# A change to a kernel

A Trainium2 kernel in Tile. Each change is traced through the code before it is run; then its result is given, and at the end why.

## The inputs

From the reference program:

~~~python
D_MODEL = 1024
BATCH = 1
SEQ = 512
DEPTH = 1
NSA_HEADS = 8
NSA_KV_GROUPS = 2
HEAD_DIM = 64
Q_PER_KV = NSA_HEADS // NSA_KV_GROUPS
NSA_WIDTH = NSA_HEADS * HEAD_DIM
KV_WIDTH = NSA_KV_GROUPS * HEAD_DIM
CMP_BLOCK = 32
CMP_STRIDE = 16
CMP_HIDDEN = 256
SLC_BLOCK = 64
SLC_TOPK = 16
SLC_QBLOCK = 64
WINDOW = 512
WIN_BLOCK = 128
FORCE_BONUS = 1000.0
SSM_GROUP = 16
SSM_GROUPS = 32
SSM_STATE = 64
SSM_WIDTH = SSM_GROUPS * SSM_GROUP
D_FF = 2816
RMS_EPS = 1e-6
IN_WIDTH = NSA_WIDTH + 6 * KV_WIDTH + 3 * NSA_HEADS + SSM_WIDTH + 2 * D_MODEL
kernel_name = "nsa_s5_gated_macaron_layer"
~~~

The reference program's inputs, by name, type and shape:

~~~text
x: float32 [1, 512, 1024]
ffn1_norm: float32 [1, 1024]
ffn1_w_gate: float32 [1, 1024, 2816]
ffn1_w_up: float32 [1, 1024, 2816]
ffn1_w_down: float32 [1, 2816, 1024]
mix_norm: float32 [1, 1024]
w_in: float32 [1, 1024, 3864]
q_norm: float32 [1, 64]
k_norm_cmp: float32 [1, 64]
k_norm_slc: float32 [1, 64]
k_norm_win: float32 [1, 64]
cmp_pos_k: float32 [1, 32, 64]
cmp_pos_v: float32 [1, 32, 64]
cmp_k_w1: float32 [1, 2048, 256]
cmp_k_w2: float32 [1, 256, 64]
cmp_v_w1: float32 [1, 2048, 256]
cmp_v_w2: float32 [1, 256, 64]
w_nsa_proj: float32 [1, 512, 1024]
ssm_lambda_re: float32 [1, 32, 64]
ssm_lambda_im: float32 [1, 32, 64]
ssm_log_step: float32 [1, 32]
ssm_b_re: float32 [1, 32, 64, 16]
ssm_b_im: float32 [1, 32, 64, 16]
ssm_c_re: float32 [1, 32, 16, 64]
ssm_c_im: float32 [1, 32, 16, 64]
ssm_d: float32 [1, 32, 16]
ssm_glu_w: float32 [1, 512, 2048]
w_out: float32 [1, 1024, 1024]
ffn2_norm: float32 [1, 1024]
ffn2_w_gate: float32 [1, 1024, 2816]
ffn2_w_up: float32 [1, 1024, 2816]
ffn2_w_down: float32 [1, 2816, 1024]
~~~

## The kernel

This version passes the check below. Parts that the changes do not touch are left out, as marked.

~~~python
import math
from contextlib import ExitStack
import numpy as np
import concourse.bass as bass
import concourse.tile as tile
from concourse import mybir
from concourse.masks import make_identity
F32 = mybir.dt.float32
F32R = mybir.dt.float32r
BF16 = mybir.dt.bfloat16
I32 = mybir.dt.int32
AF = mybir.ActivationFunctionType
ALU = mybir.AluOpType
AX = mybir.AxisListType
D = 1024
T = 512
FF = 2816
KD = D // 128
KF = FF // 128
HEADS = 8
NEG = -1e30
EPS = 1e-6
SLAB_W = {"blk": 1024, "tokk": 1024, "tokv": 840, "cmpk": 1024, "cmpv": 1024, "prod": 0, "pair": 4096}
PRI = 2000
NRAW = 5
NW = 3
SPRI = 0
LAG = 2
PVLAG = 3
PADA, PADB, PADC, PADD = 4, 0, 0, 4
EX = (0, 2, 3, 4, 7)
NH = 58
PUMP = (4, 2, 3)
STEP = (1, 3, 2, 3, 4, 3, 4, 2)
WIDE = ("ffn1",)
WARM = 9
CUT = ((0, 256), (256, 512), (512, 1024))
MAGIC = 12582912.0
FF1_CHUNKS = [(0, 6), (6, 12), (12, 17), (17, 22)]
HEAD = 4
PAIR_CHUNKS = [2, 2, 2, 3]
LEAD = "D1"
SEQ = ["2D65D7N43", "26D57N43"] + ["26D57ND43"] * 4 + ["26D57N43", "26D57N43", "26D57D43"]
def fast_steps():
    ends = [HEAD]
    for n in PAIR_CHUNKS:
        ends.append(ends[-1] + 2 * n)
    down = []
    for c, e in enumerate(ends):
        b = ends[c - 1] if c else 0
        down.append([[(c, d, f) for f in (g, g + 1) for d in range(h, h + 4)]
                     for h in range(0, KD, 4) for g in range(b, e, 2)])
    steps = [("plain", f) for f in range(HEAD)]
    queue = down.pop(0)
    left = list(PAIR_CHUNKS)
    for i, seq in enumerate([LEAD] + SEQ):
        for ch in seq:
            if ch == "D":
                steps.append(("down", queue.pop(0)))
            else:
                steps.append(("prod", i if ch == "N" else max(i - 1, 0), "P1" if ch == "N" else "P" + ch))
        if i:
            left[0] -= 1
# ... lines 64 to 68 left out
def fast_plan(p):
    out = []
    for st in fast_steps()[0]:
        if st[0] == "plain":
            f = st[1]
            out += [("blk", [(f"{p}_w_{nm}", k * 128, f * 128) for k in range(KD)]) for nm in ("gate", "up")]
        elif st[0] == "down":
            out.append(("blk", [(f"{p}_w_down", f * 128, d * 128) for _, d, f in st[1]]))
        else:
            out.append(("pair" if st[2] == "P1" else "prod", (p,) + st[1:]))
    return out
O_Q, O_KC, O_VC, O_KS, O_VS, O_KW, O_VW, O_NG, O_U, O_GN, O_GS = (
    0, 512, 640, 768, 896, 1024, 1152, 1280, 1304, 1816, 2840)
def ffn_down_order(c0, c1):
    order = [(d, f) for d in (0, 1) for f in range(c0, c1 - 1)]
    order += [(0, c1 - 1), (1, c1 - 1)]
    order += [(d, f) for d in range(2, KD) for f in range(c0, c1)]
    return order
def ffn_groups(p, c0, c1):
    head = [[0, 1]] if c0 == 0 and p in WIDE else []
    return head + [[f] for f in range(c0 + 2 * len(head), c1)]
def gu_order(fs):
    if len(fs) > 1:
        return [(f, nm, k) for k in range(KD) for f in fs for nm in ("gate", "up")]
    return [(f, nm, k) for f in fs for nm in ("gate", "up") for k in range(KD)]
def ffn_blocks(p, chunks):
    out = []
    for c0, c1 in chunks:
        for fs in ffn_groups(p, c0, c1):
            out += [(f"{p}_w_{nm}", k * 128, f * 128) for f, nm, k in gu_order(fs)]
        out += [(f"{p}_w_down", f * 128, d * 128) for d, f in ffn_down_order(c0, c1)]
    return out
def proj(col):
    return [("w_in", k * 128, col) for k in range(KD)]
def stream_plan():
    plan = []
    def blks(lst):
        assert len(lst) % 8 == 0
        for i in range(0, len(lst), 8):
            plan.append(("blk", lst[i:i + 8]))
    blks(ffn_blocks("ffn1", FF1_CHUNKS))
    cols = {"u": O_U, "kc": O_KC, "vc": O_VC, "q": O_Q, "gs": O_GS, "gn": O_GN}
    for kind in M1_ORDER + FILL:
        if kind[0] in cols:
            blks(proj(cols[kind[0]] + 128 * kind[1]))
        elif kind[0] == "gl":
            m = kind[1]
            blks([("ssm_glu_w", k * 128, D + m * 128) for k in range(4)]
                 + [("ssm_glu_w", k * 128, m * 128) for k in range(4)])
        elif kind[0] in SLAB_W:
            plan.append(kind)
    for m in range(0, KD, 2):
        if m > 2:
            blks(proj(O_GN + 128 * m))
            blks(proj(O_GN + 128 * (m + 1)))
        blks([("w_nsa_proj", k * 128, (m + a) * 128) for a in range(2) for k in range(4)])
    for m in range(KD):
        blks([("w_out", k * 128, m * 128) for k in range(KD)])
    return plan + fast_plan("ffn2")
SM = {}
_o = 0
for _n, _w in (("g1", 8), ("gm", 8), ("g2", 8), ("qn", 1), ("knc", 1), ("kns", 1), ("knw", 1),
               ("posk", 16), ("posv", 16), ("w2k", 256), ("w2v", 128),
               ("lr", 16), ("li", 16), ("ls", 16), ("dd", 16),
               ("br", 256), ("bi", 256), ("cr", 256), ("ci", 256)):
    SM[_n] = (_o, _o + _w)
    _o += _w
SM_W = _o
M1_ORDER = [("u", 0), ("u", 1), ("u", 2), ("u", 3), ("kc", 0), ("tokk", 0), ("S", 0), ("tokk", 1),
            ("cmpk", 0), ("cmpk", 1), ("vc", 0), ("S", 1), ("tokv", 0), ("tokv", 1), ("S", 2), ("cmpk", 2),
            ("tokv", 2), ("q", 0), ("Y", 1), ("kt", 0), ("cmpv", 0), ("cmpk", 3), ("Y", 0), ("cmpv", 1),
            ("q", 1), ("S", 3), ("cmpv", 2), ("ck", 0), ("q", 2), ("Y", 2), ("cmpv", 3), ("cv", 0),
            ("ck", 1), ("q", 3), ("Y", 3)]
FILL = [("gs", 2), ("gs", 1), ("gs", 0), ("gl", 1), ("gs", 3), ("gl", 0), ("gs", 5), ("gl", 2), ("gs", 4),
        ("gl", 4), ("gl", 5), ("gl", 3), ("gs", 6), ("gl", 6), ("gs", 7), ("gn", 3), ("gn", 2), ("gn", 1),
        ("gl", 7), ("gn", 0)]
class Stream:
    def __init__(self, tc, nc, pool, dram, plan):
        self.nc, self.pool, self.dram, self.plan, self.tc = nc, pool, dram, plan, tc
        self.off = []
        o = 0
        for kind, _ in plan:
            self.off.append(o)
            o += SLAB_W[kind] * 128
        self.raw, self.hi, self.lo = {}, {}, {}
        self.pairs, self.big = {}, None
        self.nload = self.nsplit = 0
        self.cur = -1
        self.pos = 8
    def load(self, upto, first=None):
        while self.nload <= min(upto, len(self.plan) - 1):
            i = self.nload
            if self.plan[i][0] in ("prod", "pair"):
                self.nload += 1
                continue
            w = SLAB_W[self.plan[i][0]]
            t = self.pool.tile([128, 1024], F32, name="wraw", tag="wraw", bufs=NRAW)
            src = self.dram[self.off[i]:self.off[i] + 128 * w].rearrange("(p c) -> p c", p=128)
            for c in self.cuts(i, w):
                (first or self.nc.sync).dma_start(t[:, c], src[:, c])
                first = None
            self.raw[i] = t
            self.nload += 1
    def cuts(self, i, w):
        return [slice(a, b) for a, b in CUT] if i == 0 else [slice(0, w)]
    def split(self, upto, between=None):
        nc = self.nc
        while self.nsplit <= min(upto, len(self.plan) - 1):
# ... lines 177 to 180 left out
            if kind in ("prod", "pair"):
                hi = self.pool.tile([128, 1024], F32R, name="whi", tag="whi", bufs=NW)
                lo = self.pool.tile([128, 1024], F32R, name="wlo", tag="wlo", bufs=NW)
# ... lines 184 to 187 left out
            elif kind not in ("cmpk", "cmpv"):
                hi = self.pool.tile([128, 1024], F32R, name="whi", tag="whi", bufs=NW)
                lo = self.pool.tile([128, 1024], F32R, name="wlo", tag="wlo", bufs=NW)
# ... lines 191 to 200 left out
        at = [j for j, e in enumerate(self.plan) if e[0] == "pair" and e[1][:2] == (p, i)]
        if not at or (p, i) in self.pairs:
# ... lines 203 to 213 left out
    def operand(self, p, i, nm):
# ... lines 215 to 218 left out
        if nm == "P6":
            add(a11, a11, a21)
        elif nm == "P7":
            add(a12, a12, a11)
            add(a11, a11, a22, ALU.subtract)
        elif nm == "P3":
            del self.pairs[p, i]
        return {"P1": a11, "P2": a12, "P6": a11, "P5": a21, "P7": a11, "P4": a22, "P3": a12}[nm]
    def slab(self, kind):
        for s in (self.cur,):
            self.hi.pop(s, None)
            self.lo.pop(s, None)
            self.raw.pop(s, None)
        self.cur += 1
        s = self.cur
        assert self.plan[s][0] == kind, (self.plan[s][0], kind)
        with self.tc.high_priority(offset=SPRI if s else 0):
            self.split(s + NW - 1)
        self.load(s + NRAW)
        return self.hi.get(s), self.lo.get(s), self.raw.get(s)
    def blk(self):
        if self.pos == 8:
            self.hl = self.slab("blk")
            self.pos = 0
        c = slice(self.pos * 128, (self.pos + 1) * 128)
        self.pos += 1
        return self.hl[0][:, c], self.hl[1][:, c]
def build(ctx, tc, xT_in, wstream, small_in, out):
    nc = tc.nc
    DU, DQ, DX = nc.sync, nc.sync, nc.sync
    V, S, G, PE = nc.vector, nc.scalar, nc.gpsimd, nc.tensor
    ctx.enter_context(tc.manual_schedule(engines={mybir.EngineType.PE}))
    cp = ctx.enter_context(tc.tile_pool(name="const", bufs=1))
    wp = ctx.enter_context(tc.tile_pool(name="wts", bufs=1))
    hp = ctx.enter_context(tc.tile_pool(name="heap", bufs=1))
    pp = ctx.enter_context(tc.tile_pool(name="psum", bufs=1, space=bass.MemoryType.PSUM))
    dp = ctx.enter_context(tc.tile_pool(name="dram", bufs=1, space=bass.MemoryType.DRAM))
    def H(name, dt=F32):
        return hp.tile([128, 512], dt, name=name, tag="h", bufs=NH)
    def B8(name, dt=F32):
        return hp.tile([128, 2048], dt, name=name, tag="b", bufs=4)
    def PS(name="ps"):
        return pp.tile([128, 512], F32, name=name, tag="ps", bufs=8)
# ... lines 262 to 266 left out
    sm = cp.tile([128, SM_W], F32, name="sm")
# ... lines 268 to 276 left out
    def smc(n, a=0, b=None):
        s, e = SM[n]
        return sm[:, s + a:(s + b if b is not None else e)]
    ident = cp.tile([128, 128], F32, name="ident")
    make_identity(nc, ident)
    ones = cp.tile([128, 128], F32, name="ones")
    G.memset(ones, 1.0)
    bd2 = cp.tile([128, 2], F32, name="bd2")
# ... lines 285 to 287 left out
    causal = cp.tile([128, 512], F32, name="causal")
# ... lines 289 to 291 left out
    cneg = cp.tile([128, 4, 32], F32, name="cneg")
# ... lines 293 to 295 left out
    c01 = cp.tile([128, 4, 32], F32, name="c01")
# ... lines 297 to 299 left out
    def rsqrt(src, scale, n, name, eps=EPS):
        w = cp.tile([128, 4, n], F32, name=name)
        x, y, u, v = (w[:, i, :] for i in range(4))
        V.tensor_scalar(x, src, scale, eps, op0=ALU.mult, op1=ALU.add)
        V.tensor_scalar(y.bitcast(I32), x.bitcast(I32), -0.5, 1597463007.0, op0=ALU.mult, op1=ALU.add)
        for _ in range(3):
            V.scalar_tensor_tensor(u, y, -0.5, x, op0=ALU.mult, op1=ALU.mult)
            V.tensor_tensor(v, u, y, op=ALU.mult)
            V.scalar_tensor_tensor(y, v, 1.5, y, op0=ALU.add, op1=ALU.mult)
        return y
    def mm3(ps, w, xh, xl, start, stop):
        hi, lo = w
        PE.matmul(ps, hi, xh, start=start, stop=False)
        PE.matmul(ps, lo, xh, start=False, stop=False)
        PE.matmul(ps, hi, xl, start=False, stop=stop)
    def feed(d, x, gain, xgh, xgl):
        h, l = H("xgh", F32R), H("xgl", F32R)
        S.activation(h, x, AF.Copy, scale=gain)
        V.scalar_tensor_tensor(l, x, gain, h, op0=ALU.mult, op1=ALU.subtract)
        xgh[d], xgl[d] = h, l
    class Norm:
        def __init__(self, nm):
            self.nm, self.acc = nm, None
        def add(self, x):
            if self.acc is None:
                self.acc = H("nacc")
                S.activation(self.acc, x, AF.Square)
            else:
                sq = H("nsq")
                S.activation(sq, x, AF.Square)
                (V if self.nm == "1" else G).tensor_tensor(self.acc, self.acc, sq, op=ALU.add)
        def a(self):
            ps = PS("nps")
            for t in range(4):
                PE.matmul(ps[:, t:t + 1], self.acc[:, t * 128:(t + 1) * 128], ones[:, 0:1],
                          start=True, stop=True)
            self.r = rsqrt(ps[:, 0:4], 1.0 / D, 4, f"nr_{self.nm}")
            self.acc = None
            dg = H("ndg")
            V.tensor_tensor(dg.rearrange("p (a b) -> p a b", a=4),
                            ident[:, None, :].to_broadcast([128, 4, 128]),
                            self.r[:, :, None].to_broadcast([128, 4, 128]), op=ALU.mult)
            self.dg = dg
        def b(self):
            ps = PS("nps2")
            PE.matmul(ps, ones, self.dg, start=True, stop=True)
            R = H("R")
            S.activation(R, ps, AF.Copy)
            self.dg = None
            self.R = R
    def ffn(p, chunks, xgh, xgl, norm, xT, nxt, tick, tock, wide=False):
        held = []
        def finish(f, pair, act):
            g = H("g")
            V.tensor_tensor(g, pair["gate"], norm.R, op=ALU.mult)
            th = H("th")
            S.activation(th, g, AF.Tanh, scale=0.5)
            u = H("u")
            V.tensor_tensor(u, pair["up"], norm.R, op=ALU.mult)
            V.scalar_tensor_tensor(g, th, 1.0, g, op0=ALU.add, op1=ALU.mult)
            V.tensor_tensor(u, g, u, op=ALU.mult)
            if wide and f < 8:
                if f % 4 == 0:
                    wt[0] = B8("ahb", F32R), B8("alb", F32R)
                ah, al = (x[:, (f % 4) * 512:(f % 4) * 512 + 512] for x in wt[0])
            else:
                ah, al = H("ah", F32R), H("al", F32R)
            S.activation(ah, u, AF.Copy)
# ... lines 368 to 370 left out
        for ci, (c0, c1) in enumerate(chunks):
            act = {}
            for fs in ffn_groups(p, c0, c1):
                pairs = {f: {nm: PS("gu") for nm in ("gate", "up")} for f in fs}
                for i, (f, nm, k) in enumerate(gu_order(fs)):
                    mm3(pairs[f][nm], ws.blk(), xgh[k], xgl[k], k == 0, k == KD - 1)
                    if i == KD - 1 and held:
                        norm.b()
                        while held:
                            finish(*held.pop(0))
                if fs[0] == 0:
                    norm.a()
                    held = [(f, pairs[f], act) for f in fs]
                else:
                    for f in fs:
                        finish(f, pairs[f], act)
                for f in fs:
                    tick()
                pairs = None
# ... lines 390 to 396 left out
            for d, f in ffn_down_order(c0, c1):
# ... lines 398 to 401 left out
                if left[d] == 0:
                    ps = pss.pop(d)
                    if last:
                        nxt(d, ps)
                    else:
                        V.scalar_tensor_tensor(xT[d], ps, 0.25, xT[d], op0=ALU.mult, op1=ALU.add)
                    tock(ci)
    def fast_ffn(p, gname, x, norm, xgh, xgl, home, nxt):
        steps, ends = fast_steps()
        X = {}
# ... lines 412 to 416 left out
        def cut(q, k, nms):
            h, l = H("xqh", F32R), H("xql", F32R)
            S.activation(h, q, AF.Copy)
            V.tensor_tensor(l, q, h, op=ALU.subtract)
            for nm, c in zip(nms, (a, b)):
                X[nm, k] = h[:, c], l[:, c]
        def side1():
            for k in range(4):
                for j in (k, k + 4):
                    xn[j] = H("xn")
                    V.scalar_tensor_tensor(xn[j], x[j], smc(gname, j, j + 1), norm.R, op0=ALU.mult, op1=ALU.mult)
                    x[j] = None
                hl = H("xqhl", F32R)
                S.activation(hl[:, a], xn[k][:, a], AF.Copy)
                V.tensor_tensor(hl[:, b], xn[k][:, a], hl[:, a], op=ALU.subtract)
                X["P1", k] = hl[:, a], hl[:, b]
                cut(xn[k + 4], k, ("P2", "P3"))
        def side2():
            for k in range(4):
                q = tt[k] = H("xt")
                V.tensor_tensor(q[:, a], xn[k][:, a], xn[k][:, b], op=ALU.subtract)
                V.scalar_tensor_tensor(q[:, b], q[:, a], -1.0, xn[k + 4][:, b], op0=ALU.mult, op1=ALU.subtract)
                cut(q, k, ("P5", "P6"))
        def side3():
            for k in range(4):
                q = H("xt")
                V.tensor_tensor(q[:, a], xn[k + 4][:, b], xn[k][:, b], op=ALU.subtract)
                V.scalar_tensor_tensor(q[:, b], tt.pop(k)[:, b], -1.0, xn[k + 4][:, a],
                                       op0=ALU.mult, op1=ALU.subtract)
                xn[k] = xn[k + 4] = None
                cut(q, k, ("P7", "P4"))
        def parts(f, u):
            ah, al = H("ah", F32R), H("al", F32R)
            S.activation(ah, u, AF.Copy)
            V.tensor_tensor(al, u, ah, op=ALU.subtract)
            act[f] = (ah, al)
        def plain_end(f, ps):
            g = H("g")
            V.tensor_tensor(g, ps["gate"], norm.R, op=ALU.mult)
            th = H("th")
            S.activation(th, g, AF.Tanh, scale=0.5)
            u = H("u")
            V.tensor_tensor(u, ps["up"], norm.R, op=ALU.mult)
            V.scalar_tensor_tensor(g, th, 1.0, g, op0=ALU.add, op1=ALU.mult)
            V.tensor_tensor(u, g, u, op=ALU.mult)
            parts(f, u)
        def quarter(f, half, c):
            if f not in ut:
                ut[f] = H("u")
            th = H("th")
            S.activation(th[:, 0:256], c[:, 0:256], AF.Tanh, scale=0.5)
            V.scalar_tensor_tensor(th[:, 0:256], th[:, 0:256], 1.0, c[:, 0:256], op0=ALU.add, op1=ALU.mult)
            V.tensor_tensor(ut[f][:, 256 * half:256 * half + 256], th[:, 0:256], c[:, 256:512], op=ALU.mult)
        def product(i, nm):
# ... lines 471 to 474 left out
            ps = bank[i, bk]
            hi, lo, _ = ws.slab("pair" if nm == "P1" else "prod")
            last = nm in ("P4", "P2", "P3")
            n = 0
# ... lines 479 to 492 left out
            if nm == "P2":
# ... lines 494 to 496 left out
                quarter(f0, 0, c)
            elif nm == "P7":
                c = H("mc")
                V.scalar_tensor_tensor(c, bank[i, "C"], -1.0, cq.pop((i, "P7")), op0=ALU.mult, op1=ALU.subtract)
                quarter(f0 + 1, 1, c)
            elif nm == "P4":
                c = H("mc")
                S.activation(c, ps, AF.Copy, scale=-1.0)
                del bank[i, bk]
                quarter(f0 + 1, 0, c)
                parts(f0 + 1, ut.pop(f0 + 1))
            elif nm == "P3":
                c = H("mc")
                V.tensor_tensor(c, ps, cq.pop((i, "P6")), op=ALU.add)
# ... lines 511 to 534 left out
        held = None
# ... lines 536 to 569 left out
    s5d = {(nme, t): dp.tile([128, 512], F32, name=f"s5{nme}{t}") for nme in ("vr", "vi", "er", "ei") for t in range(4)}
    def s5_fetch(t):
        for nme in ("vr", "vi", "er", "ei"):
            x = H(nme)
            nc.sync.dma_start(x, s5d[nme, t])
            s5[nme][t] = x
# ... lines 576 to 578 left out
        V.tensor_scalar(n, r, 1.4426950408889634, MAGIC, op0=ALU.mult, op1=ALU.add)
        yield
        V.tensor_scalar(n, n, MAGIC, None, op0=ALU.subtract)
# ... lines 582 to 589 left out
        V.scalar_tensor_tensor(p, p, 1.0, r, op0=ALU.add, op1=ALU.mult)
        V.tensor_scalar(p, p, 1.0, None, op0=ALU.add)
        yield
        V.tensor_scalar(q, n, 0.5, -0.25, op0=ALU.mult, op1=ALU.add)
        V.tensor_scalar(q, q, MAGIC, None, op0=ALU.add)
        V.tensor_scalar(q, q, MAGIC, None, op0=ALU.subtract)
        yield
        V.tensor_tensor(n, n, q, op=ALU.subtract)
# ... lines 598 to 602 left out
    def floor2(o, x):
        V.tensor_scalar(o, x, 0.5, -0.25, op0=ALU.mult, op1=ALU.add)
        V.tensor_scalar(o, o, MAGIC, None, op0=ALU.add)
        V.tensor_scalar(o, o, MAGIC, None, op0=ALU.subtract)
    def s5_prep():
        A = H("s5a")
# ... lines 609 to 612 left out
        V.tensor_tensor(a[2], lr, step, op=ALU.mult)
# ... lines 614 to 623 left out
        V.tensor_scalar(n, n, MAGIC, None, op0=ALU.subtract)
# ... lines 625 to 633 left out
        V.tensor_tensor(z, r, r, op=ALU.mult)
# ... lines 635 to 638 left out
        V.scalar_tensor_tensor(s, p, 1.0, r, op0=ALU.add, op1=ALU.mult)
# ... lines 640 to 643 left out
        V.tensor_scalar(c, p, 1.0, None, op0=ALU.add)
# ... lines 645 to 653 left out
        V.tensor_tensor(e1, o, c, op=ALU.mult)
        V.tensor_tensor(e2, n, s, op=ALU.mult)
        V.tensor_tensor(e1, e1, e2, op=ALU.add)
        V.tensor_tensor(sinw, e1, z, op=ALU.mult)
        yield
        V.tensor_tensor(e1, n, c, op=ALU.mult)
        V.tensor_tensor(e2, o, s, op=ALU.mult)
        V.tensor_tensor(e1, e1, e2, op=ALU.subtract)
        V.tensor_tensor(cosw, e1, z, op=ALU.mult)
# ... lines 663 to 667 left out
        def cmul(orr, oi, xr, xi, yr, yi):
            V.tensor_tensor(a[4], xr, yr, op=ALU.mult)
            V.tensor_tensor(a[5], xi, yi, op=ALU.mult)
            V.tensor_tensor(orr, a[4], a[5], op=ALU.subtract)
            V.tensor_tensor(a[4], xr, yi, op=ALU.mult)
            V.tensor_tensor(a[5], xi, yr, op=ALU.mult)
            V.tensor_tensor(oi, a[4], a[5], op=ALU.add)
# ... lines 675 to 679 left out
        rho = cp.tile([128, 16], F32, name="rho")
        V.tensor_tensor(a[4], mag, mag, op=ALU.mult)
        V.tensor_tensor(rho, a[4], a[4], op=ALU.mult)
# ... lines 683 to 685 left out
        V.tensor_scalar(am, pr[1], 1.0, None, op0=ALU.subtract)
        V.tensor_tensor(a[4], lr, lr, op=ALU.mult)
        V.tensor_tensor(a[5], li, li, op=ALU.mult)
        V.tensor_tensor(den, a[4], a[5], op=ALU.add)
        V.reciprocal(den, den)
        yield
        V.tensor_tensor(a[4], am, lr, op=ALU.mult)
        V.tensor_tensor(a[5], pi[1], li, op=ALU.mult)
        V.tensor_tensor(a[4], a[4], a[5], op=ALU.add)
        V.tensor_tensor(kr, a[4], den, op=ALU.mult)
        yield
        V.tensor_tensor(a[4], pi[1], lr, op=ALU.mult)
        V.tensor_tensor(a[5], am, li, op=ALU.mult)
        V.tensor_tensor(a[4], a[4], a[5], op=ALU.subtract)
        V.tensor_tensor(ki, a[4], den, op=ALU.mult)
# ... lines 701 to 704 left out
        W = [B8("wre"), B8("wim")]
# ... lines 706 to 708 left out
        t1, t2 = H("s5t1"), H("s5t2")
# ... lines 710 to 744 left out
        for hf in range(2):
# ... lines 746 to 764 left out
            for T4 in (2 * hf, 2 * hf + 1):
                X = [H("xr"), H("xi")]
# ... lines 767 to 832 left out
    def pump(n):
        with tc.high_priority(offset=-PRI):
            for _ in range(n):
                next(gen, None)
# ... lines 837 to 844 left out
    with tc.manual_schedule(engines={mybir.EngineType.Activation, mybir.EngineType.DVE}):
# ... lines 846 to 857 left out
        gk = cp.tile([128, 3], F32, name="gk")
# ... lines 859 to 862 left out
    spill = dp.tile([KD, 128, 512], F32, name="xspill")
    def after1(d, ps):
        x = xT[d]
        V.scalar_tensor_tensor(x, ps, 0.25, x, op0=ALU.mult, op1=ALU.add)
        feed(d, x, smc("gm", d, d + 1), xmh, xml)
        nm.add(x)
        DX.dma_start(spill[d], x)
        xT[d] = None
    ffn("ffn1", FF1_CHUNKS, xgh, xgl, n1, xT, after1, lambda: pump(PUMP[0]),
        lambda ci: pump(PUMP[1 if ci == 0 else 2]))
    for _ in gen:
        pass
    def gelu2(ps, n):
        y, w = H("ge1"), H("ge2")
        S.activation(y[:, :n], ps, AF.Square)
        V.tensor_scalar(w[:, :n], y[:, :n], 0.044715, 1.0, op0=ALU.mult, op1=ALU.add)
        V.tensor_tensor(w[:, :n], ps, w[:, :n], op=ALU.mult)
        S.activation(y[:, :n], w[:, :n], AF.Tanh, scale=math.sqrt(2.0 / math.pi))
        V.scalar_tensor_tensor(y[:, :n], y[:, :n], 1.0, ps, op0=ALU.add, op1=ALU.mult)
        return y[:, :n]
    Sst = {}
    ud = [dp.tile([128, 512], F32, name=f"ud{t}") for t in range(4)]
    gd = [[dp.tile([128, 512], F32, name=f"gd{t}{x}") for x in range(2)] for t in range(4)]
    Up = [None] * 4
    def mm_proj(ps):
        for k in range(KD):
            mm3(ps, ws.blk(), xmh[k], xml[k], k == 0, k == KD - 1)
    def u_evac(t, ps):
        u = H("u5")
        V.tensor_tensor(u.rearrange("p (a j) -> p j a", a=4), ps.rearrange("p (j a) -> p j a", a=4),
                        nm.R.rearrange("p (j a) -> p j a", a=4), op=ALU.mult)
        DU.dma_start(ud[t], u)
        up = H("up")
        src = ud[t].rearrange("(q c) (a j) -> a c q j", q=4, a=4)
        for a_ in range(4):
            DU.dma_start(up[32 * a_:32 * a_ + 32].rearrange("p (q j) -> p q j", q=4), src[a_])
        Up[t] = up
    upend = []
    s5_fetch(0)
    for t in range(4):
        ps = PS("pu")
        mm_proj(ps)
        upend.append(ps)
        if t == 0:
# ... lines 907 to 914 left out
    R = nm.R
    r = nm.r
    rx = cp.tile([128, 3, 4], F32, name="rx")
    V.tensor_tensor(rx[:, 0], r, r, op=ALU.mult)
    V.tensor_scalar(rx[:, 1], r, 0.5, None, op0=ALU.mult)
    def cmp_evac(ps):
        e = H("kce")
        ev = e.rearrange("p (g s) -> p g s", g=2)
        pv = ps.rearrange("p (s a) -> p a s", a=2)
        rv = R.rearrange("p (s a) -> p a s", a=2)
        for g in range(2):
            h = slice(64 * g, 64 * g + 64)
            for a_ in range(2):
                V.tensor_tensor(ev[64 * a_:64 * a_ + 64, g, :], pv[h, a_, :], rv[h, a_, :], op=ALU.mult)
        return e
    def cmp_blocks(e, pos):
        bq = []
        ev = e.rearrange("p (g s q) -> p q g s", g=2, q=8)
        for hf in range(2):
            b = H("bq")
            G.tensor_tensor(b[:, :496].rearrange("p (q g i) -> p q g i", q=8, g=2),
                            ev[:, :, :, hf:hf + 31],
                            smc(pos, 8 * hf, 8 * hf + 8)[:, :, None, None].to_broadcast([128, 8, 2, 31]),
                            op=ALU.add)
            bq.append(b)
        return bq
    blkc = {}
    def cmp_proj(nme):
        ps = PS("pc")
        mm_proj(ps)
        blkc[nme] = cmp_blocks(cmp_evac(ps), {"kc": "posk", "vc": "posv"}[nme])
    def s5_state(t):
# ... lines 947 to 959 left out
        V.tensor_tensor(m[0], pv[0], er, op=ALU.mult)
        V.tensor_tensor(m[1], pv[1], ei, op=ALU.mult)
        V.tensor_tensor(m[2], pv[0], ei, op=ALU.mult)
        V.tensor_tensor(m[3], pv[1], er, op=ALU.mult)
# ... lines 964 to 974 left out
        V.tensor_tensor(p0, sr, er, op=ALU.mult)
        V.tensor_tensor(p1, si, ei, op=ALU.mult)
        V.tensor_tensor(p2, si, er, op=ALU.mult)
        V.tensor_tensor(p3, sr, ei, op=ALU.mult)
# ... lines 979 to 987 left out
    def s5_out(t):
        ps = PS("s5y")
# ... lines 990 to 997 left out
        g = gelu2(ps, 512)
        gh, gl = H("gh", F32R), H("gl", F32R)
        S.activation(gh, g, AF.Copy)
        V.tensor_tensor(gl, g, gh, op=ALU.subtract)
        for x, (tl, lst) in enumerate(((gh, gT[0]), (gl, gT[1]))):
            DU.dma_start(gd[t][x], tl.bitcast(F32))
            o = H("gT", F32R)
# ... lines 1005 to 1023 left out
    def tok_k_end():
        kraw = [H("kraw0"), H("kraw1")]
        ksum = cp.tile([128, 4, 4], F32, name="ksum")
# ... lines 1027 to 1048 left out
    gate = cp.tile([128, 4, 24], F32, name="gate")
    def tok_v(s_):
        if s_ == 0:
            st_["pv"] = [PS("pv") for _ in range(4)]
        pvt = st_["pv"]
        hi, lo, _ = ws.slab("tokv")
        for kk in range(3 if s_ < 2 else 2):
            k = 3 * s_ + kk
            c = slice(kk * 280, (kk + 1) * 280)
# ... lines 1058 to 1062 left out
    def tok_v_end():
        pvt = st_.pop("pv")
        for t in range(4):
            for b in range(2):
                v4 = V2[b][t // 2].rearrange("p (t g c) -> p t g c", t=2, g=2)[:, t % 2]
                src = pvt[t][:, b * 128:(b + 1) * 128].rearrange("p (g d) -> p g d", g=2)
                S.activation(v4[:, :, 0:64], src, AF.Copy, scale=r[:, t:t + 1])
                V.scalar_tensor_tensor(v4[:, :, 64:128], src, r[:, t:t + 1], v4[:, :, 0:64],
                                       op0=ALU.mult, op1=ALU.subtract)
            S.activation(gate[:, t, :], pvt[t][:, 256:280], AF.Tanh, scale=rx[:, 1, t:t + 1])
        V.tensor_scalar(gate, gate, 0.5, 0.5, op0=ALU.mult, op1=ALU.add)
    K2 = []
    def k_turn():
        kd = st_.pop("kd")
        for i in range(4):
            ps = PS("kt")
            for t in range(4):
                PE.transpose(ps[:, t * 128:(t + 1) * 128], kd[t][:, i * 128:(i + 1) * 128], ident)
            k2, tmp = H("k2", F32R), H("k2t", F32R)
            gcol = gk[:, i // 2:i // 2 + 1]
            S.activation(k2[0:64], ps[0:64], AF.Copy, scale=gcol[0:64])
            S.activation(tmp[64:128], ps[64:128], AF.Copy, scale=gcol[64:128])
            V.scalar_tensor_tensor(k2[64:128], ps[64:128], gcol[64:128], tmp[64:128],
                                   op0=ALU.mult, op1=ALU.subtract)
            K2.append(k2)
    VC = H("VC", F32R)
# ... lines 1089 to 1102 left out
    def cmp_k_end():
        hk = st_.pop("cmpk")
        ps = PS("kc")
        for hf in range(2):
            PE.matmul(ps[:, 0:62], smc("w2k", hf * 128, hf * 128 + 128), hk[:, hf * 62:hf * 62 + 62],
                      start=hf == 0, stop=hf == 1)
        kcs = H("kcs")
        S.activation(kcs[:, 0:62], ps[:, 0:62], AF.Square)
        st_["kc"] = ps, kcs
    def cmp_k_norm():
        ps, kcs = st_.pop("kc")
# ... lines 1114 to 1121 left out
        tv = tmp[:, 0:62].rearrange("p (g i) -> p g i", g=2)
        S.activation(k2v[0:64], kv3[0:64], AF.Copy, scale=gk[0:64, 2:3])
        S.activation(tv[64:128], kv3[64:128], AF.Copy, scale=gk[64:128, 2:3])
        V.scalar_tensor_tensor(k2v[64:128], kv3[64:128], gk[64:128, 2:3], tv[64:128],
                               op0=ALU.mult, op1=ALU.subtract)
# ... lines 1127 to 1130 left out
    def cmp_v_mid():
        hv = st_.pop("cmpv")
        hrep = H("hrep")
        V.memset(hrep, 0.0)
        hrv = hrep.rearrange("p (f g r i) -> p f g r i", f=2, g=2, r=4)
        for hf in range(2):
            V.tensor_copy(hrv[:, hf, :, :, 0:31],
                          hv[:, hf * 62:hf * 62 + 62].rearrange("p (g i) -> p g i", g=2)[:, :, None, :]
                          .to_broadcast([128, 2, 4, 31]))
        st_["hrep"] = hrep
    def cmp_v_end():
        hrep = st_.pop("hrep")
        ps = PS("vc")
        for g in range(2):
            for hf in range(2):
                PE.matmul(ps[:, g * 64:g * 64 + 64], hrep[:, hf * 256 + g * 128:hf * 256 + g * 128 + 128],
                          smc("w2v", hf * 64, hf * 64 + 64), start=hf == 0, stop=hf == 1)
        vcv = VC[:, 0:256].rearrange("p (g c) -> p g c", g=2)
        psv = ps[:, 0:128].rearrange("p (g d) -> p g d", g=2)
        S.activation(vcv[:, :, 0:64], psv, AF.Copy, scale=0.5)
        V.scalar_tensor_tensor(vcv[:, :, 64:128], psv, 0.5, vcv[:, :, 0:64], op0=ALU.mult, op1=ALU.subtract)
    Qh, Ql = [None] * HEADS, [None] * HEADS
    qsq = {}
    def q_tile(t):
        ps = PS("pq")
        mm_proj(ps)
        qsq[t] = H("qsq")
        S.activation(qsq[t], ps, AF.Square)
        for e in range(2):
            hd = 2 * t + e
            a_, b = slice(64 * e, 64 * e + 64), slice(64 - 64 * e, 128 - 64 * e)
            Qh[hd], Ql[hd] = H("qh", F32R), H("ql", F32R)
            S.activation(Qh[hd][a_], ps[a_], AF.Copy)
            V.tensor_tensor(Ql[hd][a_], ps[a_], Qh[hd][a_], op=ALU.subtract)
            for x in (Qh[hd], Ql[hd]):
                DQ.dma_start(x[b].bitcast(F32), x[a_].bitcast(F32))
    qs = cp.tile([128, 4, 8], F32, name="qs")
    def q_scale():
        pq2 = st_.pop("pq2")
        V.tensor_tensor(qs, pq2[:, 0:32].rearrange("p (a b) -> p a b", a=4),
                        rx[:, 0, :, None].to_broadcast([128, 4, 8]), op=ALU.mult)
        qy = rsqrt(qs.rearrange("p a b -> p (a b)"), 1.0 / 64, 32, "qn_")
        V.scalar_tensor_tensor(qs, qy.rearrange("p (a b) -> p a b", a=4), 0.125,
                               r[:, :, None].to_broadcast([128, 4, 8]), op0=ALU.mult, op1=ALU.mult)
    def q_sums(t):
        if t == 0:
            st_["pq2"] = PS("pq2")
        sq = qsq.pop(t)
        for tt in range(4):
            PE.matmul(st_["pq2"][:, tt * 8 + 2 * t:tt * 8 + 2 * t + 2], sq[:, tt * 128:(tt + 1) * 128], bd2,
                      start=True, stop=True)
    for kind, i in M1_ORDER[4:]:
        if kind in ("kc", "vc"):
            cmp_proj(kind)
        elif kind == "S":
            s5_state(i)
        elif kind == "Y":
            s5_out(i)
        elif kind == "tokk":
            tok_k(i)
            if i == 1:
                tok_k_end()
        elif kind == "tokv":
            tok_v(i)
            if i == 2:
                tok_v_end()
        elif kind == "kt":
            k_turn()
        elif kind in ("cmpk", "cmpv"):
            cmp_hidden(kind, i, blkc["kc" if kind == "cmpk" else "vc"])
            if i == 3:
                del blkc["kc" if kind == "cmpk" else "vc"]
        elif kind == "q":
            q_tile(i)
            if i:
                q_sums(i - 1)
        elif kind == "ck":
            (cmp_k_end, cmp_k_norm)[i]()
        elif kind == "cv":
            cmp_v_mid()
    s5.clear()
    ms = [None] * KD
    tg, tn = {}, {}
    def filler():
        for kind, m in FILL:
            if kind == "gl":
                pv, pg = PS("fv"), PS("fg")
                for ps in (pg, pv):
                    for k in range(4):
                        mm3(ps, ws.blk(), gT[0][k], gT[1][k], k == 0, k == 3)
                        yield
                t1 = H("ft1")
                S.activation(t1, pg, AF.Tanh, scale=0.25)
                a_ = H("fa")
                V.scalar_tensor_tensor(a_.rearrange("p (j a) -> p a j", a=4),
                                       t1.rearrange("p (a j) -> p a j", a=4), 1.0,
                                       pv.rearrange("p (a j) -> p a j", a=4), op0=ALU.add, op1=ALU.mult)
                V.scalar_tensor_tensor(a_, tg.pop(m), 1.0, a_, op0=ALU.add, op1=ALU.mult)
                ms[m] = a_
            else:
                px = PS("fx")
                for k in range(KD):
                    mm3(px, ws.blk(), xmh[k], xml[k], k == 0, k == KD - 1)
                    yield
                t1 = H("fs")
                V.tensor_tensor(t1, px, R, op=ALU.mult)
                S.activation(t1, t1, AF.Tanh, scale=0.5)
                (tg if kind == "gs" else tn)[m] = t1
    fill = filler()
    def pad(n):
        for _ in range(n):
            next(fill, None)
    PTc = [None, None]
    csc = {}
    def c_scores(g):
        ps = PS("cs")
        for hh in range(4):
            PE.matmul(ps, k2z[g][:, hh * 128:hh * 128 + 128], Qh[4 * g + hh], start=hh == 0, stop=False)
            PE.matmul(ps, k2z[g][:, hh * 128:hh * 128 + 128], Ql[4 * g + hh], start=False, stop=hh == 3)
        sc = H("csc")
        S.activation(sc, ps, AF.Copy)
        csc[g] = sc
    def c_soft(g):
        ps = PS("cs2")
        for t in range(4):
            PE.transpose(ps[:, t * 128:(t + 1) * 128], csc[g][:, t * 128:(t + 1) * 128], ident)
        sc = H("csc")
        csc[g] = sc
        v4 = lambda x: x.rearrange("p (t h c) -> p t h c", t=4, h=4)
        b4 = [128, 4, 4, 32]
        V.tensor_tensor(v4(sc), v4(ps), cneg[:, :, None, :].to_broadcast(b4), op=ALU.add)
        cm = cp.tile([128, 3, 4, 4], F32, name=f"cm{g}")
        V.tensor_reduce(cm[:, 0], v4(sc), axis=AX.X, op=ALU.max)
        qg = qs[:, :, 4 * g:4 * g + 4]
        V.tensor_tensor(v4(sc), v4(sc), qg[:, :, :, None].to_broadcast(b4), op=ALU.mult)
        V.tensor_tensor(cm[:, 0], cm[:, 0], qg, op=ALU.mult)
        V.tensor_tensor(v4(sc), v4(sc), cm[:, 0, :, :, None].to_broadcast(b4), op=ALU.subtract)
        S.activation(sc, sc, AF.Exp)
# ... lines 1269 to 1275 left out
    def c_turn(g):
        sc = csc.pop(g)
        ps = PS("ct")
        for t in range(4):
            PE.transpose(ps[:, t * 128:(t + 1) * 128], sc[:, t * 128:(t + 1) * 128], ident)
        h, l = H("pch", F32R), H("pcl", F32R)
        S.activation(h, ps, AF.Copy)
        V.tensor_tensor(l, ps, h, op=ALU.subtract)
        PTc[g] = (h, l)
    oh, ol = [None] * 4, [None] * 4
    att = {}
    def scores(hd, b, t):
        g, n = hd // 4, (t + 1) * 128
        ps = PS("sc")
# ... lines 1290 to 1293 left out
        w = cp.tile([128, 8], F32, name="aw", tag="aw", bufs=8)
# ... lines 1295 to 1298 left out
        V.tensor_scalar(w[:, 1:2], w[:, 0:1], qc, -1.0, op0=ALU.mult, op1=ALU.mult)
        S.activation(p[:, :n], p[:, :n], AF.Exp, bias=w[:, 1:2], scale=qc, accum_out=w[:, 2:3])
        V.reciprocal(w[:, 3:4], w[:, 2:3])
        V.tensor_scalar(p[:, :n], p[:, :n], w[:, 3:4], gate[:, t, 8 * (b + 1) + hd:8 * (b + 1) + hd + 1],
                        op0=ALU.mult, op1=ALU.mult)
        att[hd, b, t] = p
    PT = {}
    def turn(hd, b, t):
        p, n = att.pop((hd, b, t)), (t + 1) * 128
        if t == 0:
            PT[hd, b] = (B8("pth", F32R), B8("ptl", F32R))
        h, l = (x.rearrange("p (k q) -> p k q", k=4)[:, 0:t + 1, t * 128:n] for x in PT[hd, b])
        ps = PS("pt")
        for k in range(t + 1):
            PE.transpose(ps[:, k * 128:(k + 1) * 128], p[:, k * 128:(k + 1) * 128], ident)
        pv = ps[:, :n].rearrange("p (k q) -> p k q", k=t + 1)
        S.activation(h, pv, AF.Copy)
        V.tensor_tensor(l, pv, h, op=ALU.subtract)
    po = {}
    of = {}
# ... lines 1319 to 1327 left out
        ps = po[hd]
# ... lines 1329 to 1354 left out
    c_scores(0)
    pad(PADD)
    c_scores(1)
    pad(PADC)
    pend = []
    for i in range(len(units) + LAG + PVLAG):
        if i < len(units):
            scores(*units[i])
        pad(STEP[min(i, 7)] if i < len(units) else 4)
        if i in extra:
            extra[i]()
        if LAG <= i < len(units) + LAG:
            u = units[i - LAG]
            turn(*u)
            if u[2] == 3:
                pend.append((i + PVLAG - 1, u))
        while pend and pend[0][0] <= i:
            u = pend.pop(0)[1]
            weigh(u[0], u[1])
    for _ in fill:
        pass
    for _, u in pend:
        weigh(u[0], u[1])
    gT = K2 = V2 = VC = PTc = k2z = None
    mh, ml = [None] * KD, [None] * KD
    for m in range(0, KD, 2):
        if m > 2:
            for a_ in range(2):
                ps = PS("gn")
                mm_proj(ps)
                t1 = H("gt")
                V.tensor_tensor(t1, ps, R, op=ALU.mult)
                S.activation(t1, t1, AF.Tanh, scale=0.5)
                tn[m + a_] = t1
        for a_ in range(2):
            ps = PS("ns")
            for k in range(4):
                mm3(ps, ws.blk(), oh[k], ol[k], k == 0, k == 3)
            t1 = tn.pop(m + a_)
            V.scalar_tensor_tensor(t1, t1, 1.0, ps, op0=ALU.add, op1=ALU.mult)
            V.scalar_tensor_tensor(t1, ms[m + a_], 0.25, t1, op0=ALU.mult, op1=ALU.add)
            ms[m + a_] = None
            h, l = H("mh", F32R), H("ml", F32R)
            S.activation(h, t1, AF.Copy)
            V.tensor_tensor(l, t1, h, op=ALU.subtract)
            mh[m + a_], ml[m + a_] = h, l
    xgh, xgl = [None] * KD, [None] * KD
    n2 = Norm("2")
    home = dp.tile([KD, 128, 512], F32, name="xhome")
    for m in range(KD):
        x = H("x2")
        nc.sync.dma_start(x, spill[m])
        xT[m] = x
    for m in range(KD):
        ps = PS("wo")
        for k in range(KD):
            mm3(ps, ws.blk(), mh[k], ml[k], k == 0, k == KD - 1)
        x = xT[m]
        V.scalar_tensor_tensor(x, ps, 0.5, x, op0=ALU.mult, op1=ALU.add)
        if m % 4 == 0:
            wide = B8("xglb", F32R)
        h, l = H("xgh", F32R), wide[:, (m % 4) * 512:(m % 4) * 512 + 512]
        S.activation(h, x, AF.Copy, scale=smc("g2", m, m + 1))
        V.scalar_tensor_tensor(l, x, smc("g2", m, m + 1), h, op0=ALU.mult, op1=ALU.subtract)
        xgh[m], xgl[m] = h, l
# ... lines 1420 to 1422 left out
    def after2(d, ps, x):
        V.scalar_tensor_tensor(x, ps, 0.25, x, op0=ALU.mult, op1=ALU.add)
        nc.sync.dma_start(out[d * 128:(d + 1) * 128, :], x)
    fast_ffn("ffn2", "g2", xT, n2, xgh, xgl, home, after2)
def pack(inp):
    A = {k: np.asarray(v) for k, v in inp.items()}
    W = {k: A[k][0] for k in ("ffn1_w_gate", "ffn1_w_up", "ffn1_w_down", "w_in", "w_nsa_proj",
                              "ssm_glu_w", "w_out", "ffn2_w_gate", "ffn2_w_up", "ffn2_w_down")}
    wi = W["w_in"]
    tokk = np.concatenate([wi[:, O_KS:O_KS + 128], wi[:, O_KW:O_KW + 128]], 1).reshape(8, 128, 256)
    tokv = np.concatenate([wi[:, O_VS:O_VS + 128], wi[:, O_VW:O_VW + 128], wi[:, O_NG:O_NG + 24]],
                          1).reshape(8, 128, 280)
    tokv = np.concatenate([tokv, np.zeros((1, 128, 280), tokv.dtype)], 0)
    def cmpw(w):
        return w.reshape(16, 2, 64, 256).transpose(1, 2, 0, 3).reshape(128, 16 * 256)
    cw = {"cmpk": cmpw(A["cmp_k_w1"][0]), "cmpv": cmpw(A["cmp_v_w1"][0])}
    parts = []
    for kind, v in stream_plan():
        if kind == "blk":
            s = np.stack([W[n][r:r + 128, c:c + 128] for n, r, c in v], 1)
        elif kind == "prod":
            continue
        elif kind == "pair":
            p, i, _ = v
            for f in (HEAD + 2 * i, HEAD + 2 * i + 1):
# ... lines 1448 to 1450 left out
            continue
        elif kind == "tokk":
            s = tokk[v * 4:v * 4 + 4].transpose(1, 0, 2)
        elif kind == "tokv":
            s = tokv[v * 3:v * 3 + 3].transpose(1, 0, 2)
        else:
            s = cw[kind][:, v * 1024:(v + 1) * 1024]
        parts.append(np.ascontiguousarray(s).reshape(-1))
    wstream = np.concatenate(parts)
    def col(v):
        return v.reshape(8, 128).T
    def dup(v):
        return np.concatenate([v, v])[:, None]
    def pos(p):
        return p.reshape(16, 2, 64).transpose(1, 2, 0).reshape(128, 16)
    def gp(v):
        return v.reshape(16, 128).T
# ... lines 1468 to 1484 left out
def kernel(**inputs):
    import concourse.bacc as bacc
    from concourse.bass_utils import run_bass_kernel_spmd
    nc = bacc.Bacc("TRN2", target_bir_lowering=False, num_devices=1)
    arrays = pack(inputs)
    aps = [nc.dram_tensor(n, a.shape, F32, kind="ExternalInput").ap() for n, a in arrays.items()]
    out = nc.dram_tensor("outT", (D, T), F32, kind="ExternalOutput").ap()
    with tile.TileContext(nc) as tc, ExitStack() as ctx:
        build(ctx, tc, *aps, out)
    r = run_bass_kernel_spmd(nc, [arrays], core_ids=[0])
    return np.ascontiguousarray(r.results[0]["outT"].T)[None]
~~~

## The check

Each version is built for the chip and then run in the instruction-level simulator with its race detector on. The run must end, and the outputs must be finite and agree with the reference within bounds. A version can fail by a data race, a semaphore race, a deadlock, NaN or inf, wrong values, a read of memory that it has not written, or a refusal by the build. The simulator fills memory that was never written with NaN and refuses most reads of bytes that still belong to an earlier tile. Tile gives a tile its slot at its first write; tiles of one tag take their slots in the order in which the code first writes them, while other ready work may be reordered; a deadlock over slots is found when the kernel is built.

## Change 1, to the kernel above

~~~diff
--- before.py
+++ after.py
@@ -22,14 +22,14 @@
 EPS = 1e-6
 SLAB_W = {"blk": 1024, "tokk": 1024, "tokv": 840, "cmpk": 1024, "cmpv": 1024, "prod": 0, "pair": 4096}
 PRI = 2000
-NRAW = 5
+NRAW = 7
 NW = 3
 SPRI = 0
 LAG = 2
 PVLAG = 3
 PADA, PADB, PADC, PADD = 4, 0, 0, 4
 EX = (0, 2, 3, 4, 7)
-NH = 58
+NH = 54
 PUMP = (4, 2, 3)
 STEP = (1, 3, 2, 3, 4, 3, 4, 2)
 WIDE = ("ffn1",)
~~~

### Trace

1. Hunk 1, first line: `NRAW = 5` becomes 7. It sets `bufs=NRAW` of tag "wraw" ([128, 1024] F32) and the reach of `self.load(s + NRAW)`. Hunk 1, second line: `NH = 58` becomes 54. It sets `bufs=NH` of tag "h", the [128, 512] tiles that `H(...)` makes. No PSUM bank, shape or index is altered.

2. Does the space still fit? A wraw slot is 1024*4 = 4096 bytes per partition, so two more cost 8192. An "h" slot is 512*4 = 2048, so four fewer give back 8192. The net is 0 bytes, and the pools total what they did.

3. Does the deeper prefetch read or overwrite a wrong slab? At slab 0, `self.split(s + NW - 1)` asks for splits up to entry 2 and `self.load(s + NRAW)` extends the loads to plan entry 7. Eight tiles on seven slots means entry 7 takes entry 0's slot, and the split of 0 is already issued. In a middle trip s, entry s+7 can reuse the slot of s. Before, s+5 could reuse the slot of s, so the distance equals the slot count in both. At the end `min(upto, len(self.plan) - 1)` stops the loop, and "prod" and "pair" are skipped. Tile orders the slot reuse by the tile's accessors.

4. Can the queue jam? For a "cmpk" slab the raw tile is read directly, and the load of s+7 is written before those reads. That load waits at most for reads of slab s, whose data is already loaded, so nothing behind it on `nc.sync` is needed for those reads. How `fetch` takes its tiles for a pair is left out; no finding rests on it.

5. How many "h" tiles must live together around the start of attention? Printed lines give these. `xmh` and `xml`: 8+8 = 16, needed by `mm3(px, ws.blk(), xmh[k], xml[k], ...)` and later by `mm_proj`. `R`: 1. `gT`: 2*4 = 8, needed by the "gl" fillers. `Qh`, `Ql`: 16, from `H("qh", F32R), H("ql", F32R)`. `K2`: 4. `VC`: 1. That is 46 with allocation visible.

6. What else is held? `hrep = H("hrep")` is kept in `st_` from "cv" until `cmp_v_end`, which the order list does not call and which first writes `VC` only after reading `hrep`: 47 at most. `V2[b][t // 2]` views 2*2*128 = 512 columns, two per branch, 4 tiles, and `k2z[g]` is sliced by 128 to 512 columns, 2 tiles. Their allocations are left out, but the widths match "h": 53 at most if they are there. `qsq[3]` adds one until `q_sums(3)`.

7. Run `s5_out(3)`, the last entry of `M1_ORDER`, after `("q", 3)`. With gT at 6 the standing set is at most 53 - 2 + 1 = 52. Then `g` from `gelu2` is 1, `gh, gl` are 2: 55 at most. The `o = H("gT", F32R)` tiles follow. If each tile is freed right after its last accessor, the peak falls to about 54; otherwise it is up to 57. The old 58 covers both; 54 is at best exact.

8. Run on into attention. `c_scores(0)` writes `sc = H("csc")`: at most 53 + 1 = 54. `c_scores(1)` writes another: 55. Can a slot come free first? csc[0] is read by the transposes in `c_soft(0)`, which is called later, and on PE the order is the written one (`manual_schedule`). Those matmuls are after `c_scores(1)`. hrep is freed only by `cmp_v_end`, whose call is not printed before this point. The K, Q and xm tiles wait for scores and fillers, all later.

9. Does pressure keep growing? `scores` leaves `p` in `att` until `turn`, LAG = 2 trips later, so three are pending. The fillers add `fs` tiles through `tg` until "gl" consumes them. All ask after step 8 with 54 slots. First writes follow code order within a tag, so a blocked request cannot be overtaken by one that would lead to a release.

10. Could the four lost slots show as wrong data instead? A slot is reassigned only after its releases, so shortage shows as waiting, not as stale bytes.

11. Weighing: the wraw half closes and bytes balance. The heap half takes four slots from a set that counts to about 55 with tiles pinned by later work. The forecast is a slot deadlock found at build; the doubt is the unseen V2, k2z and release points.

Verdict before the run: it deadlocks (chance of passing: 27 in 100).

### Result

The version deadlocked.

~~~text
DeadlockException: Deadlock detected!
Tile whi_5058 (needed by I-5060, InstActivation from kernel.py::193) is waiting for a slot of tag 'whi' (without tag= or offset=, a tile's tag is its name) of pool 'wts' (bufs=3); all of that tag's slots are held by whi_4745, whi_4844, whi_4947.
Tile wraw_5287 (needed by I-5288, InstDMACopy from kernel.py::168) is waiting for a slot of tag 'wraw' (without tag= or offset=, a tile's tag is its name) of pool 'wts' (bufs=7); all of that tag's slots are held by wraw_4555, wraw_4639, wraw_4749, wraw_4848, wraw_4951, wraw_5062, wraw_5173.
Tile pcl_4890 (needed by I-4892, InstTensorTensor from kernel.py::1283) is waiting for a slot of tag 'h' of pool 'heap' (bufs=54); all of that tag's slots are held by R_3387, VC_3491, fs_4631, fs_4741, fs_4839, gT_4091, gT_4097, gT_4199, gT_4205, gT_4399, gT_4405, gT_4539, gT_4545, k2_4107, k2_4117, k2_4127, k2_4137, pch_4793, pch_4889, pcl_4794, qh_4060, qh_4253, qh_4259, qh_4358, qh_4364, qh_4498, qh_4504, ql_4061, ql_4254, ql_4260, ql_4359, ql_4365, ql_4499, ql_4505, v2_3486, v2_3487, v2_3488, v2_3489, xgh_3047, xgh_3073, xgh_3107, xgh_3147, xgh_3187, xgh_3220, xgh_3251, xgh_3276, xgl_3048, [cut]
If the tiles on a line above must be live at the same time, raise bufs= for their tag or give some of them another tag.
  line 1492, in kernel: with tile.TileContext(nc) as tc, ExitStack() as ctx:
~~~

## Trying a fix

Steps 8 and 9 point at this fault: `NH = 54` is too small in attention. The request stuck is `pcl_4890` in `c_turn(1)`; tag "h" (bufs=54) holds `pch`/`pcl` tiles, seven `qh`, seven `ql` and three `fs` tiles from early fillers, with the list cut inside `xgl`.

~~~diff
--- before.py
+++ after.py
@@ -23,14 +23,14 @@
 SLAB_W = {"blk": 1024, "tokk": 1024, "tokv": 840, "cmpk": 1024, "cmpv": 1024, "prod": 0, "pair": 4096}
 PRI = 2000
-NRAW = 7
+NRAW = 6
 NW = 3
 SPRI = 0
 LAG = 2
 PVLAG = 3
-PADA, PADB, PADC, PADD = 4, 0, 0, 4
+PADA, PADB, PADC, PADD = 4, 0, 0, 0
 EX = (0, 2, 3, 4, 7)
-NH = 54
+NH = 56
 PUMP = (4, 2, 3)
-STEP = (1, 3, 2, 3, 4, 3, 4, 2)
+STEP = (0, 0, 0, 0, 0, 0, 0, 1)
 WIDE = ("ffn1",)
 WARM = 9
~~~

One extra raw slot costs 4096 bytes and two fewer heap slots return them, so space stays level with the passing version. The smaller pads push the three `fs` tiles, and the `ft1`/`fa` pair, past `c_turn(1)`; the fillers still run in the same stream order and drain before `gT` is dropped. The risk is a heap peak above 56 that fillers do not cause, such as in `fast_ffn`, whose product lines are partly left out. Chance of passing: 66 in 100.

The patched version passed the check.

The run confirms that 56 heap slots, six raw slots and the later fillers build and pass together; it was not run on a chip, and no run tested any of these alone. The patch cures the shortage, giving up one of the two added raw slots, half the heap cut and early filler overlap. That the `fs` tiles move past `c_turn(1)` guesses at its left-out call. The try is wrong that the `ft1`/`fa` pair moves past it: the message holds three `fs` tiles and no `fa`, which `ms` would keep, so the first "gl" filler had not ended before `pcl_4890` even with the old pads. Step 8 names `c_scores(1)`, a place the build got past.

## Why change 1 failed

Tiles of one tag are first written in code order, and a slot comes free only after its tile's last accessor. A request that finds every slot held therefore blocks each later request of its tag until one is released. The message prints 47 holders of tag "h", and the seven further `xgl` tiles that the cut likely hides make 54, so `pcl_4890` is the 55th. The `fs` tiles wait for "gl" fillers, which themselves ask for `ft1` and `fa` after it, and the PE order written under `manual_schedule` can hold the other releasing work behind what is blocked. The lines that would show the whole cycle are partly left out. The "whi" and "wraw" lines of the message are then likely followers.

Before the change, `NH = 58` covered these same lines with the same early fillers.

On a chip. The build stops while the instructions are being ordered, so no program exists and nothing reaches a chip.

The trace in hindsight. The forecast was right. Steps 5 and 9 decided it with their long-lived tiles and code-order first writes; step 8 had the mechanism, later releases.

Step 8 is false about the place: "`c_scores(1)` writes another: 55", with no slot coming free. The message shows the build past that point, at the second pcl.

Its totals are one too high, since they count `VC`, first written only in `cmp_v_end`, beside `hrep`; they also rest on step 6's guess about k2z, and it does not ask whether k2z[0] comes free after `c_scores(0)`, its last printed read. Step 9's count of three pending `p` tiles of `scores` as "h" tiles is not borne out: the printed holders, with the likely rest of the xgl set, fill the tag without one.

Step 6's v2 guess is confirmed by four v2 holders. Its k2z placement stays a guess: no k2z stands among the printed holders, but its printed reads end in `c_scores`, so it could have been released by then. No hrep stands there either, so if it took a slot of this tag, that slot had been released before the second pcl. Step 7 never fixed its peak. The result settles that 54 slots are too few with the original pads. The patched version shows that 56 suffice with smaller pads, not how many the original pads need.

To carry over. When a shared tag's `bufs` is cut, count the tiles still owed a later read or write at each new first write through the busiest phase. If the request exceeds the slots and every release waits for that request, through data, through the code order of first writes in a tag or through an engine's kept order, Tile deadlocks at build. A release that is merely written later but can be scheduled first does not.
